# A change to a kernel

A Trainium2 kernel in raw Bass. Each change is traced through the code before it is run; then its result is given, and at the end why.

## The inputs

From the reference program:

~~~python
D_MODEL = 1024
BATCH = 1
SEQ = 256
DEPTH = 2
HEAD_DIM = 64
ROPE_THETA = 10000.0
Q_BLOCK = 128
LN_EPS = 1e-5
ALPHA = (2 * DEPTH) ** 0.25
BETA = (8 * DEPTH) ** -0.25
DIL_PATTERNS = ((128, 1), (512, 4), (2048, 16))
A_GROUPS = len(DIL_PATTERNS)
A_HEADS_PER_GROUP = 4
A_HEADS = A_GROUPS * A_HEADS_PER_GROUP
A_QKV = 3 * A_HEADS * HEAD_DIM
A_OUT = A_HEADS_PER_GROUP * HEAD_DIM
B_Q_HEADS = 8
B_KV_HEADS = 2
B_GROUP = B_Q_HEADS // B_KV_HEADS
B_Q = B_Q_HEADS * HEAD_DIM
B_KV = 3 * 2 * B_KV_HEADS * HEAD_DIM
B_GATE = 3 * B_Q_HEADS
CMP_STRIDE = 16
CMP_LEN = 2 * CMP_STRIDE
CMP_HIDDEN = 256
SLC_BLOCK = 64
SLC_TOPK = 8
WIN = 512
D_IN = A_QKV + B_Q + B_KV + B_GATE + 2 * D_MODEL
MEM_LEN = 256
X_HEADS = 4
X_DIM = X_HEADS * HEAD_DIM
D_FF = 2816
CONV_W = 3
kernel_name = 'hybrid_dilated_nsa_deepnorm_decoder'
_drawn_inputs = setup_inputs
def setup_inputs(seed: int = 0) -> dict:
    key = jax.random.key(seed)
    ks = jax.random.split(key, 23)
    D = D_MODEL
    L = DEPTH
    return {
        'x': _normal(ks[0], (BATCH, SEQ, D), 1.0),
        'mem': _normal(ks[1], (BATCH, MEM_LEN, D), 1.0),
        'w_in': _normal(ks[2], (L, D, D_IN), D ** -0.5),
        'cmp_pos': _normal(ks[3], (L, 2, CMP_LEN, HEAD_DIM), 0.02),
        'cmp_w1': _normal(ks[4], (L, 2, CMP_LEN * HEAD_DIM, CMP_HIDDEN), (CMP_LEN * HEAD_DIM) ** -0.5),
        'cmp_b1': _normal(ks[5], (L, 2, CMP_HIDDEN), 0.01),
        'cmp_w2': _normal(ks[6], (L, 2, CMP_HIDDEN, HEAD_DIM), CMP_HIDDEN ** -0.5),
        'w_branch_a': _normal(ks[7], (L, A_OUT, D), A_OUT ** -0.5),
        'w_branch_b': _normal(ks[8], (L, B_Q, D), B_Q ** -0.5),
        'w_mix_out': _normal(ks[9], (L, D, D), BETA * D ** -0.5),
        'ln1_g': 1.0 + _normal(ks[10], (L, D), 0.02),
        'ln1_b': _normal(ks[11], (L, D), 0.02),
        'w_xq': _normal(ks[12], (L, D, X_DIM), D ** -0.5),
        'w_xkv': _normal(ks[13], (L, D, 2 * X_DIM), D ** -0.5),
        'w_xo': _normal(ks[14], (L, X_DIM, D), BETA * X_DIM ** -0.5),
        'ln2_g': 1.0 + _normal(ks[15], (L, D), 0.02),
        'ln2_b': _normal(ks[16], (L, D), 0.02),
        'w_up': _normal(ks[17], (L, D, 2 * D_FF), D ** -0.5),
        'conv_w': _normal(ks[18], (L, CONV_W, 2 * D_FF), CONV_W ** -0.5),
        'conv_b': _normal(ks[19], (L, 2 * D_FF), 0.01),
        'w_down': _normal(ks[20], (L, D_FF, D), BETA * D_FF ** -0.5),
        'ln3_g': 1.0 + _normal(ks[21], (L, D), 0.02),
        'ln3_b': _normal(ks[22], (L, D), 0.02),
    }
def setup_inputs(seed=0):
    import zlib
    import numpy as np
    out = dict(_drawn_inputs(seed))
    spreads = {}
    factors = {'cmp_pos': 34.401, 'cmp_b1': 64.0, 'conv_b': 8.0}
    for name, (base, spread) in spreads.items():
        noise = np.random.default_rng([zlib.crc32(name.encode()), seed]).standard_normal(out[name].shape)
        drawn = base * np.exp(spread * noise) if base else spread * noise
        out[name] = jnp.asarray(drawn.astype(out[name].dtype))
    for name, factor in factors.items():
        out[name] = (out[name] * factor).astype(out[name].dtype)
    return out
~~~

## The kernel

This version passes the check below. Parts that the changes do not touch are left out, as marked.

~~~python
from contextlib import ExitStack
import numpy as np
import concourse.bass as bass
from concourse import mybir
F32 = mybir.dt.float32
F32R = mybir.dt.float32r
BF16 = mybir.dt.bfloat16
I32 = mybir.dt.int32
ACT = mybir.ActivationFunctionType
ALU = mybir.AluOpType
AX = mybir.AxisListType
P = 128
D = 1024
S = 256
TT = S // P
DEPTH = 2
HD = 64
KT = D // P
A_GROUPS, A_HPG = 3, 4
DIL = ((128, 1), (512, 4), (2048, 16))
BQ_HEADS, BKV_HEADS = 8, 2
# ... lines 22 to 32 left out
N_BG = 3 * BQ_HEADS
COL_GATE = COL_BG + N_BG
UNIT = 2048
# ... lines 36 to 42 stand in the diff
            u += [("cmp", kv, half) for kv in (0, 1) for half in (0, 1)]
# ... lines 44 to 71 stand in the diff
def groups_until(kind):
    n = 0
# ... lines 74 to 76 left out
            if other == kind:
                return n
# ... lines 79 to 85 stand in the diff
F_ID, F_COS, F_SIN, F_BD, F_KC, F_KS, F_END = 0, 128, 256, 384, 392, 456, 520
B_ID, B_A0, B_A1, B_B0, B_B1, B_C, B_END = 0, 128, 512, 1280, 1408, 1664, 1696
T_CONV, T_CB, T_POS, T_B1, T_END = 0, 132, 176, 208, 212
def shape_constants():
    half = HD // 2
# ... lines 91 to 97 left out
    for tt in range(TT):
# ... lines 99 to 107 left out
    for tt, at_a, at_b in ((0, B_A0, B_B0), (1, B_A1, B_B1)):
# ... lines 109 to 118 left out
def hybrid_decoder_kernel(nc, w, const_f, const_b, out):
    with ExitStack() as ctx:
        def sb(name, shape, dt=F32):
            return ctx.enter_context(nc.sbuf_tensor(name, shape, dt))
        def sem(name):
            return ctx.enter_context(nc.semaphore(name))
        raw = sb("raw", [P, RAW, UNIT])
# ... lines 126 to 128 left out
        hT_hi = sb("hT_hi", [P, KT, S], F32R)
        hT_lo = sb("hT_lo", [P, KT, S], F32R)
        memT_hi = sb("memT_hi", [P, KT, S], F32R)
        memT_lo = sb("memT_lo", [P, KT, S], F32R)
        cf = sb("cf", [P, F_END])
        cb = sb("cb", [P, B_END], BF16)
        ptab = sb("ptab", [P, T_END])
        w2 = sb("w2", [P, 2, 2, HD])
        hid = sb("hid", [P, 2, 2, BQ_HEADS, 16])
        kcT = sb("kcT", [P, 16])
        cs = sb("cs", [P, BQ_HEADS, 16])
        bgt = sb("bgt", [P, TT, N_BG])
        stat = sb("stat", [P, 4, 64])
        coef = sb("coef", [P, 64])
# ... lines 143 to 156 left out
        mem_n = arena_0("mem_n", [P, TT, D], 0)
        arena_1 = arena("arena_1", 16384)
        staging = arena_1("staging", [P, 2, TT, 512], 0)
        rope_a = arena_1("rope_a", [P, TT, 512], 8192)
        rope_b = arena_1("rope_b", [P, TT, 512], 12288)
        xv = arena_1("xv", [P, 2, S], 0)
        probT = arena_1("probT", [P, 2, 768], 3072)
        y = arena_1("y", [P, TT, 768], 9216)
        conv_y = arena_1("conv_y", [P, 2, 2, 2, S], 0)
        gelu_a = arena_1("gelu_a", [P, 2, S], 8192)
        hidf = arena_1("hidf", [P, 2, S], 10240)
        arena_2 = arena("arena_2", 16384)
        gates = arena_2("gates", [P, 4, TT, 512], 0)
        cmpx = arena_2("cmpx", [P, TT, 4, 2, HD], 0)
        xT2 = arena_2("xT2", [P, 4, S], 4096)
        blk_hi = arena_2("blk_hi", [P, 2, 16, 2 * NBLK], 8192, F32R)
        blk_lo = arena_2("blk_lo", [P, 2, 16, 2 * NBLK], 12288, F32R)
        vcbd = arena_2("vcbd", [P, BQ_HEADS, HD], 8192)
        kcn = arena_2("kcn", [16, 4, P], 10240)
        vcn = arena_2("vcn", [P, HD], 12288)
# ... lines 177 to 186 left out
        const_staged = arena_3("const_staged", [P, B_END], 0)
# ... lines 188 to 193 left out
        prm_b = arena_3("prm_b", [4, P], 12288 + 3072)
        va = sb("va", [P, TT, 768])
        bv = sb("bv", [P, TT, 2, P])
        swT = sb("swT", [P, 2, S])
        xkT = sb("xkT", [P, 2, S])
        ps = ctx.enter_context(nc.psum_tensor("ps", [P, 8, 512], F32))
        flat = ps[:, :, :].rearrange("p b n -> p (b n)")
        ident = cf[:, F_ID:F_ID + P]
        identb = cb[:, B_ID:B_ID + P]
        const_loaded = sem("const_loaded")
        masks_loaded = sem("masks_loaded")
        cb_ready = sem("cb_ready")
        x_loaded = [sem(f"x_loaded{i}") for i in range(TT)]
        mem_loaded = sem("mem_loaded")
        raw_loaded = [sem(f"raw_loaded{i}") for i in range(RAW)]
        hi_split = sem("hi_split")
        lo_split = sem("lo_split")
        unit_used = sem("unit_used")
# ... lines 212 to 215 left out
        z_evac = sem("z_evac")
        zt_turned = sem("zt_turned")
        zt_evac = sem("zt_evac")
        roped = sem("roped")
        hid_zeroed = sem("hid_zeroed")
        blkf_ready = sem("blkf_ready")
# ... lines 222 to 238 left out
        xkv_ready = sem("xkv_ready")
# ... lines 240 to 266 left out
        def unit_view(t, slot, name):
            kind = name[0]
            if kind == "bg":
                return t[:, slot, 0:KT * N_BG].rearrange("p (k n) -> p k n", k=KT)
            k = {"z": 4, "gate": 4, "wb": 4, "xkv": 4, "mix": 4, "wa": 2, "xo": 2, "down": 2}.get(kind, 8)
            return t[:, slot, :].rearrange("p (k n) -> p k n", k=k)
        def unit_source(layer, name):
            kind = name[0]
            if kind in ("z", "gate"):
                col = 512 * name[1] + (COL_GATE if kind == "gate" else 0)
                src = w["w_in"][layer, 512 * name[2]:512 * (name[2] + 1), col:col + 512]
            elif kind == "bg":
                src = w["w_in"][layer, :, COL_BG:COL_BG + N_BG]
            elif kind == "cmp":
                src = w["cmp_w1"][layer, name[1], 1024 * name[2]:1024 * (name[2] + 1), :]
            elif kind == "wa":
                src = w["w_branch_a"][layer, :, :]
            elif kind == "wb":
                src = w["w_branch_b"][layer, :, 512 * name[1]:512 * (name[1] + 1)]
            elif kind == "xkv":
                src = w["w_xkv"][layer, 512 * name[1]:512 * (name[1] + 1), :]
            elif kind == "mix":
                src = w["w_mix_out"][layer, 512 * name[2]:512 * (name[2] + 1), 512 * name[1]:512 * (name[1] + 1)]
            elif kind == "xq":
                src = w["w_xq"][layer, :, :]
            elif kind == "xo":
                src = w["w_xo"][layer, :, :]
            elif kind == "ua":
                src = w["w_up"][layer, :, 256 * name[1]:256 * (name[1] + 1)]
            elif kind == "ug":
                src = w["w_up"][layer, :, FF + 256 * name[1]:FF + 256 * (name[1] + 1)]
            else:
                src = w["w_down"][layer, 256 * name[1]:256 * (name[1] + 1), :]
            return src.rearrange("(k p) n -> p k n", p=P)
        def item_width(tt):
            return P * (tt + 1)
        def item_rows(item):
            kind, heads, tt = item
            return 1 if kind == "A" else 2 * len(heads) if kind == "B" else BQ_HEADS
# ... lines 306 to 311 stand in the diff
            return 1024 * (1 + i % 2)
        TURNED, OUT = 6 * 512, 7 * 512 + 256
        block = ctx.enter_context(nc.Block())
        @block.sync
        def _(sp):
            def load_x(tt):
# ... lines 318 to 335 stand in the diff
            sp.wait_ge(out_stored, 16 * TT)
        @block.gpsimd
        def _(pool):
            pool.memset(hid[:, :, :, :, :], 0.0).then_inc(hid_zeroed, 1)
            for layer in range(DEPTH):
                if layer:
                    pool.wait_ge(x_evac, layer * PER["x"])
                t = w["conv_w"][layer].rearrange("i (t p) -> t i p", p=P)
                pool.dma_start(prm_c[:, 0:3, :], t).then_inc(prm_loaded, 16)
# ... lines 345 to 348 left out
                t = w["cmp_b1"][layer].rearrange("v (m p) -> (v m) p", p=P)
                pool.dma_start(prm_b[:, :], t).then_inc(prm_loaded, 16)
                t = w["cmp_w2"][layer].rearrange("v (m p) d -> p v m d", p=P)
                pool.dma_start(w2[:, :, :, :], t).then_inc(prm_loaded, 16)
                for k, (g, b) in enumerate((("ln1_g", "ln1_b"), ("ln2_g", "ln2_b"), ("ln3_g", "ln3_b"))):
                    if k == 0:
                        pool.wait_ge(probT_done, NI * (layer + 1))
                    else:
                        pool.wait_ge(ln_done, layer * PER["ln"] + 4 * k)
                    pool.dma_start(gb[:, 0, :], w[g][layer:layer + 1, :].partition_broadcast(P)).then_inc(gb_loaded, 16)
                    pool.dma_start(gb[:, 1, :], w[b][layer:layer + 1, :].partition_broadcast(P)).then_inc(gb_loaded, 16)
        @block.scalar
# ... lines 361 to 378 stand in the diff
                               ps[:, bank, :].rearrange("p (t n) -> p t n", n=P),
# ... lines 380 to 386 stand in the diff
                hT_high(g, 4 + g, hT_hi, 4 * (g % 2), g // 2)
            for layer in range(DEPTH):
                base = layer * PER["z_evac"]
                zt = layer * PER["zt"]
                group = [0]
                def turn_evac(place):
                    for kind in Z_GROUPS.get(place, ()):
                        for tt in range(TT if kind in TWO else 1):
                            act.wait_ge(zt_turned, zt + group[0] + 1)
                            bank = ps[:, 4 + group[0] % 4, :].rearrange("p (t n) -> p t n", n=P)
                            cols = slice(tt * P, (tt + 1) * P)
# ... lines 398 to 401 left out
                            elif kind == "bq":
                                last = act.copy(bqT[:, :, cols], bank)
                            elif kind == "sw":
                                last = act.copy(swT[:, :, cols], bank[:, 0:2, :])
                            elif kind == "hid":
                                kv = tt
                                for m in (0, 1):
                                    src = ps[:, 4 + group[0] % 4, 2 * NBLK * m:2 * NBLK * (m + 1)].rearrange("p (g n) -> p g n", g=2)
                                    dst = hid[:, kv, m, 0:BKV_HEADS, 0:NBLK]
                                    if kv == 1:
                                        dst = hid[:, kv, m, :, 0:NBLK].rearrange("p (g r) n -> p g r n", g=2)
# ... lines 413 to 418 left out
                            elif kind == "kct":
                                last = act.copy(kcT[:, 0:NBLK], bank[:, 0, 0:NBLK])
                            else:
                                last = act.copy(qkT[:, 4 * kind:4 * kind + 4, cols], bank)
                            last.then_inc(zt_evac, 1)
                            group[0] += 1
                if layer == 0:
                    act.wait_ge(hid_zeroed, 1)
                for place, c in enumerate(Z_PLACES):
                    if c == "cmp":
                        ahead(layer, ("cmp", 1, 1))
                        used(layer, ("cmp", 1, 1))
                        act.copy(hidn[:, :, :], ps[0:2 * NBLK, 0:2, 0:CMP_HID]).then_inc(z_evac, 1)
# ... lines 432 to 436 left out
                    if place in STAGING_FREE:
                        act.wait_ge(zt_turned, zt + STAGING_FREE[place])
# ... lines 439 to 458 left out
                    last.then_inc(z_evac, 1)
                    turn_evac(place - 1)
                    if place == 1:
                        act.wait_ge(prm_turned, layer + 1)
                        act.copy(ptab[:, :], ps[:, 4, 0:T_END]).then_inc(ptab_ready, 1)
                    if place == 1 and layer == 0:
                        act.wait_ge(masks_loaded, 16)
                        act.copy(cb[:, :], const_staged[:, :]).then_inc(cb_ready, 1)
                        for g in range(4):
                            hT_high(4 + g, 4 + (g + 1) % 4, memT_hi, 4 * (g % 2), g // 2)
                    if place == 2:
                        act.wait_ge(blkf_ready, 2 * (layer + 1))
                        act.copy(blk_hi[:, :, :, :], blkf[:, :, :, :]).then_inc(blk_hi_ready, 1)
                ahead(layer, ("bg",))
                used(layer, ("bg",))
                act.activation(bgt[:, :, :], ps[:, 0:2, 0:N_BG], ACT.Tanh, scale=0.5).then_inc(z_evac, 1)
# ... lines 475 to 493 left out
                def outputs_high(g):
# ... lines 495 to 516 stand in the diff
                            used(layer, ("gate", q // 4, 1))
                            act.activation(gates[:, q // 4, :, :], ps[:, 0:2, :], ACT.Tanh, scale=0.5).then_inc(z_evac, 1)
# ... lines 519 to 529 left out
                def queries(tt):
# ... lines 531 to 535 left out
                    act.copy(xq_n[:, tt, :], ps[:, 4 + 2 * tt, 0:S]).then_inc(xqn_ready, 1)
# ... lines 537 to 552 left out
                layer_norm_high(layer, 0, 1)
                x_exponentials(1)
# ... lines 555 to 567 stand in the diff
                        ahead(layer, (name, it))
                        used(layer, (name, it))
# ... lines 570 to 584 left out
                    if it >= 2:
                        used(layer, ("down", it - 2))
                    act.copy(hid_hi[:, it % 2, :, :], hidf[:, :, :]).then_inc(hid_hi_ready, 1)
# ... lines 588 to 594 stand in the diff
            done = [0]
# ... lines 596 to 599 left out
                ins.then_inc(dve_step, 1)
# ... lines 601 to 615 stand in the diff
                src = ps[:, bank, :].rearrange("p (t n) -> p t n", n=P)
                dve.wait_ge(hT_hi_ready, group + 1)
                if scale is None:
                    last = dve.tensor_tensor(lo[:, tile0:tile0 + 4, cols], src, high, ALU.subtract)
                else:
                    last = dve.scalar_tensor_tensor(out=lo[:, tile0:tile0 + 4, cols], in0=src, scalar=scale, in1=high,
                                                    op0=ALU.mult, op1=ALU.subtract)
                last.then_inc(hT_lo_ready, 1)
            def layer_norm(layer, k, tt, last_unit, between=None):
# ... lines 625 to 631 stand in the diff
                                                  in1=ps[:, 2 * tt + c, :], op0=ALU.mult, op1=ALU.add))
# ... lines 633 to 653 left out
                for e in range(8):
                    before = steps[0]
                    cols = slice(P * e, P * (e + 1))
# ... lines 657 to 661 left out
                for c in (0, 1):
                    cols = slice(512 * c, 512 * (c + 1))
                    dve.scalar_tensor_tensor(out=h[:, tt, cols], in0=h[:, tt, cols], scalar=r,
# ... lines 665 to 671 stand in the diff
                hT_low(g, 4 + g, hT_hi, hT_lo, 4 * (g % 2), g // 2)
            dve.wait_ge(const_loaded, 16)
            for layer in range(DEPTH):
                base = layer * PER["z_evac"]
                zt = layer * PER["zt"]
                def rope(place, n_heads):
                    dve.wait_ge(z_evac, base + place + 1)
                    if rope_count[0]:
                        dve.wait_ge(roped, rope_count[0])
# ... lines 681 to 701 left out
                    last.then_inc(roped, 1)
                for place, c in enumerate(Z_PLACES):
# ... lines 704 to 708 left out
                    if place == 2:
                        dve.wait_ge(ptab_ready, layer + 1)
                        dve.wait_ge(zt_evac, zt + groups_until("cmp"))
# ... lines 712 to 798 left out
                def outputs_low(g):
                    dve.wait_ge(yT_hi_ready, layer * PER["yt"] + g + 1)
# ... lines 801 to 806 left out
                for i, item in enumerate(ITEMS):
# ... lines 808 to 811 left out
                    if i == TURN_A:
# ... lines 813 to 822 stand in the diff
                        out_evac(i - 1)
# ... lines 824 to 846 left out
                out_evac(NI - 1)
                for g in (1, 2):
# ... lines 849 to 859 stand in the diff
                    dve.wait_ge(a_gated, 2 * (layer + 1))
# ... lines 861 to 869 left out
                def x_maximum(x):
                    mx, shift = xstat[:, 0, 2 * x:2 * x + 2], xstat[:, 1, 2 * x:2 * x + 2]
                    dve.wait_ge(x_scores, layer * PER["x"] + x + 1)
# ... lines 873 to 875 left out
                def x_probabilities(x):
# ... lines 877 to 882 left out
                    else:
                        dve.wait_ge(pv_done, NI * (layer + 1))
                    dve.tensor_copy(probT[:, x % 2, 0:512], ps[:, 4 + x % 2, :]).then_inc(x_probT, 1)
                def x_outputs(x):
                    tt, j = x // 2, x % 2
                    settle()
                    dve.wait_ge(x_pv, layer * PER["x"] + x + 1)
# ... lines 890 to 893 left out
                def xo_low(tt):
                    dve.wait_ge(xoT_hi_ready, layer * TT + tt + 1)
                    cols = slice(tt * P, (tt + 1) * P)
                    dve.tensor_tensor(xoT_lo[:, :, cols], ps[:, 4 * tt, 0:S].rearrange("p (t n) -> p t n", t=2),
                                      xoT_hi[:, :, cols].bitcast(F32), ALU.subtract).then_inc(xoT_lo_ready, 1)
# ... lines 899 to 911 left out
                x_outputs(2)
# ... lines 913 to 923 stand in the diff
                        ahead(layer, (name, it))
# ... lines 925 to 947 left out
                ahead(layer, ("down", FF_IT - 1))
                more = layer < DEPTH - 1
# ... lines 950 to 956 stand in the diff
            def product(dst, s_hi, s_lo, m_hi, m_lo, start, stop):
                pe.matmul(dst, s_hi, m_hi, start=start, stop=False, skip_group_check=True)
# ... lines 959 to 965 stand in the diff
                for b, src in enumerate(sources):
                    last = pe.transpose(ps[:, bank, b * P:(b + 1) * P], src, ident)
                last.then_inc(group_sem, 1)
            def turn_h(tt, half, bank):
                turn(hT_turned, bank, [h[:, tt, 512 * half + P * b:512 * half + P * (b + 1)] for b in range(4)])
# ... lines 971 to 977 stand in the diff
                    k = k_of + kk
                    for tt in tiles:
# ... lines 980 to 985 stand in the diff
                    layer_norm_turn(layer - 1, 2, tt)
# ... lines 987 to 991 left out
            for layer in range(DEPTH):
                base = layer * PER["z_evac"]
                zt = layer * PER["zt"]
                ht = HT0 + layer * PER["ht"]
# ... lines 996 to 998 left out
                def compression_turn(kind, kv, bank):
                    if kind == "hid":
                        pe.wait_ge(z_evac, base + Z_PLACES.index("cmp") + 1)
# ... lines 1002 to 1004 left out
                    elif kind == "cmp2":
                        pe.wait_ge(zt_evac, zt + groups_until("hid"))
# ... lines 1007 to 1018 left out
                def z_turn(place):
                    for kind in Z_GROUPS.get(place, ()):
                        for tt in range(TT if kind in TWO else 1):
                            bank = 4 + group[0] % 4
                            if group[0] == 0:
                                pe.wait_ge(ptab_ready, layer + 1)
                                if layer == 0:
                                    pe.wait_ge(hT_lo_ready, HT0)
# ... lines 1027 to 1090 left out
                def scores(i):
# ... lines 1092 to 1111 left out
                    elif kind == "B":
# ... lines 1113 to 1117 left out
                        for a, hd in enumerate(heads):
                            kv = hd // 4
# ... lines 1120 to 1135 left out
                def outputs_turn_y(g):
                    turn(yT_done, (6, 6, 7)[g], [y[:, tt, P * (2 * g + t):P * (2 * g + t + 1)] for t in (0, 1) for tt in range(TT)])
                def branch(name, tile0, n_tiles, col, bank0, tiles=range(4), token_tiles=range(TT)):
                    whi, wlo = take(layer, name)
                    for k in tiles[:n_tiles]:
                        for tt in token_tiles:
                            cols = slice(tt * P, (tt + 1) * P)
                            last = product(ps[:, bank0 + tt, :], yT_hi[:, tile0 + k, cols], yT_lo[:, tile0 + k, cols],
                                           whi[:, k, col:col + 512], wlo[:, k, col:col + 512], k == 0, k == n_tiles - 1)
                    return last
# ... lines 1146 to 1173 stand in the diff
                            pe.wait_ge(z_evac, base + BG_EVAC + c)
                        two = range(2 * (q % 2), 2 * (q % 2) + 2)
                        last = columns(layer, ("gate", c, half), two, 0, 512, 4 * half, 7)
                        if q % 2:
                            last.then_inc(unit_used, 1)
                def prob_turn(i):
                    pe.wait_ge(exp_done, layer * NI + i + 1)
                    if i == TURN_A:
                        pe.wait_ge(yT_lo_ready, layer * PER["yt"] + 1)
                    if i:
                        pe.wait_ge(probT_evac, layer * NI + i)
                    for b in range(item_blocks(ITEMS[i])):
                        if b == 4:
                            pe.wait_ge(o_evac, layer * NI + i)
                        last = pe.transpose(flat[:, TURNED + P * b:TURNED + P * (b + 1)], prob[:, i % 2, P * b:P * (b + 1)], ident)
                    last.then_inc(probT_done, 1)
                def values(i):
                    kind, heads, tt = ITEMS[i]
                    pe.wait_ge(probT_evac, layer * NI + i + 1)
                    if i:
                        pe.wait_ge(o_evac, layer * NI + i)
# ... lines 1195 to 1203 left out
                    elif kind == "B":
                        for a, hd in enumerate(heads):
                            kv = hd // 4
# ... lines 1207 to 1239 left out
                def mix(n, half, tt):
                    whi, wlo = take(layer, ("mix", n, half))
# ... lines 1242 to 1262 left out
                def queries(tt):
                    pe.wait_ge(hT_lo_ready, ht + 6 + 2 * tt)
                    whi, wlo = take(layer, ("xq",))
                    cols = slice(tt * P, (tt + 1) * P)
# ... lines 1267 to 1303 left out
                def output_product(tt):
                    pe.wait_ge(xoT_lo_ready, layer * TT + tt + 1)
                    whi, wlo = take(layer, ("xo",))
                    cols = slice(tt * P, (tt + 1) * P)
# ... lines 1308 to 1311 left out
                    last.then_inc(res_done if tt == 0 else unit_used, 1)
# ... lines 1313 to 1330 left out
                x_values(3)
                outputs_turn(1)
# ... lines 1333 to 1338 stand in the diff
                    pe.wait_ge(hid_lo_ready, layer * PER["ffn"] + it + 1)
                    whi, wlo = take(layer, ("down", it))
                    for tt in range(TT):
                        cols = slice(tt * P, (tt + 1) * P)
# ... lines 1343 to 1347 left out
                        if tt == 1:
                            last.then_inc(unit_used, 1)
# ... lines 1350 to 1355 stand in the diff
                        whi, wlo = take(layer, (name, it))
                        for j in (0, 1):
                            cols = slice(j * P, (j + 1) * P)
# ... lines 1359 to 1361 left out
                        last.then_inc(unit_used, 1)
# ... lines 1363 to 1365 left out
                if layer < DEPTH - 1:
                    pe.wait_ge(conv_done, PER["conv"] * (layer + 1))
# ... lines 1368 to 1382 left out
~~~

## The check

Each version is built for the chip and then run in the instruction-level simulator with its race detector on. The run must end, and the outputs must be finite and agree with the reference within bounds. A version can fail by a data race, a semaphore race, a deadlock, NaN or inf, wrong values, a read of memory that it has not written, or a refusal by the build. The simulator fills memory that was never written with NaN and refuses most reads of bytes that still belong to an earlier tile.

## Change 1, to the kernel above

~~~diff
--- before.py
+++ after.py
@@ -36,7 +36,7 @@
 RAW, SPLIT = 3, 4
 Z_PLACES = (4, 5, 0, 1, "cmp", 2, 3, 6)
 FF_IT = FF // 256
-def plan_units():
+def plan_units(layer):
     u = []
     for c in Z_PLACES:
         if c == "cmp":
@@ -44,28 +44,36 @@
         else:
             u += [("z", c, half) for half in (0, 1)]
     u += [("bg",)]
-    u += [("xkv", 0), ("xkv", 1)]
+    if layer == 0:
+        u += [("xkv", 0), ("xkv", 1)]
     u += [("gate", c, half) for c in range(4) for half in (0, 1)]
     u += [("wa",), ("wb", 0), ("wb", 1)]
     u += [("mix", n, half) for half in (0, 1) for n in (0, 1)]
     u += [("xq",), ("xo",)]
+    u = [(layer, name) for name in u]
+    if layer < DEPTH - 1:
+        u += [(layer + 1, ("xkv", half)) for half in (0, 1)]
     for it in range(FF_IT):
-        u += [("ua", it), ("ug", it)]
+        u += [(layer, ("ua", it)), (layer, ("ug", it))]
         if it:
-            u += [("down", it - 1)]
-    u += [("down", FF_IT - 1)]
-    return u
-UNITS = plan_units()
+            u += [(layer, ("down", it - 1))]
+    return u + [(layer, ("down", FF_IT - 1))]
+UNITS = [unit for layer in range(DEPTH) for unit in plan_units(layer)]
 NU = len(UNITS)
-UNIT_AT = {name: i for i, name in enumerate(UNITS)}
+UNIT_AT = {unit: i for i, unit in enumerate(UNITS)}
 ITEMS = [("A", h, tt) for h in range(A_HPG) for tt in range(TT)]
 ITEMS += [("C", None, tt) for tt in range(TT)]
 ITEMS += [("B", (2 * p, 2 * p + 1), 0) for p in range(BQ_HEADS // 2)]
 ITEMS += [("B", (h,), 1) for h in range(BQ_HEADS)]
 NI = len(ITEMS)
-FIRST_GATE = 4
 TURN_A = 12
-assert FIRST_GATE + 16 == NI - 2
+FILL_WA = NI - 2
+def first_gate(layer):
+    return 4 if layer == 0 else 2
+def gate_quarter(layer, i):
+    q = i - first_gate(layer)
+    return q if 0 <= q < 16 else None
+assert first_gate(0) + 16 <= FILL_WA and TURN_A > 2 * A_HPG
 Z_GROUPS = {1: ["cmp", "bq"], 2: [0], 3: [1], 4: ["hid"], 5: [2, "cmp2"], 6: ["kct"], 7: ["sw"]}
 TWO = ("cmp", "bq", "hid", "sw", 0, 1, 2)
 Z_T = sum(2 if kind in TWO else 1 for v in Z_GROUPS.values() for kind in v)
@@ -79,7 +87,7 @@
 STAGING_FREE = {2: groups_until("bq"), 3: groups_until("bq"), 5: groups_until(1), 7: groups_until(2)}
 ROPES_BEFORE = {"bq": 2, 0: 3, 1: 4, 2: 5, "sw": 6}
 BG_EVAC = len(Z_PLACES) + 1
-PER = dict(unit=NU, z_evac=BG_EVAC + 4, zt=Z_T, roped=6, item=NI, yt=3, ht=16, ln=12, conv=2 * FF_IT, ffn=FF_IT, x=4)
+PER = dict(z_evac=BG_EVAC + 4, zt=Z_T, roped=6, item=NI, yt=3, ht=16, ln=12, conv=2 * FF_IT, ffn=FF_IT, x=4)
 HT0 = 8
 def start_group(layer):
     return HT0 + layer * PER["ht"] - 4 if layer else 0
@@ -306,6 +314,8 @@
         def item_blocks(item):
             kind, heads, tt = item
             return 1 if kind == "C" else 3 * (tt + 1) if kind == "A" else 4
+        def turned_bank(k, tt):
+            return 0 if (k, tt) == (1, 1) else 4 + 2 * tt
         def stat_column(i):
             return sum(item_rows(x) for x in ITEMS[:i])
         def score_at(i):
@@ -318,18 +328,16 @@
                 sp.dma_start(h[:, tt, :], w["x"][0, tt * P:(tt + 1) * P, :]).then_inc(x_loaded[tt], 16)
             load_x(0)
             sp.dma_start(cf[:, :], const_f).then_inc(const_loaded, 16)
-            for layer in range(DEPTH):
-                for u, name in enumerate(UNITS):
-                    n = layer * NU + u
-                    if n >= RAW:
-                        sp.wait_ge(lo_split, n - RAW + 1)
-                    if n == 1:
-                        load_x(1)
-                    if n == 7:
-                        sp.dma_start(const_staged[:, :], const_b).then_inc(masks_loaded, 16)
-                    if n == 5:
-                        sp.dma_start(mem_n[:, :, :], w["mem"][0].rearrange("(t p) d -> p t d", p=P)).then_inc(mem_loaded, 16)
-                    sp.dma_start(unit_view(raw, n % RAW, name), unit_source(layer, name)).then_inc(raw_loaded[n % RAW], 16)
+            for n, (layer, name) in enumerate(UNITS):
+                if n >= RAW:
+                    sp.wait_ge(lo_split, n - RAW + 1)
+                if n == 1:
+                    load_x(1)
+                if n == 7:
+                    sp.dma_start(const_staged[:, :], const_b).then_inc(masks_loaded, 16)
+                if n == 5:
+                    sp.dma_start(mem_n[:, :, :], w["mem"][0].rearrange("(t p) d -> p t d", p=P)).then_inc(mem_loaded, 16)
+                sp.dma_start(unit_view(raw, n % RAW, name), unit_source(layer, name)).then_inc(raw_loaded[n % RAW], 16)
             for tt in range(TT):
                 sp.wait_ge(ln_done, DEPTH * PER["ln"] - 2 * TT + 2 * tt + 2)
                 sp.dma_start(out[0, tt * P:(tt + 1) * P, :], h[:, tt, :]).then_inc(out_stored, 16)
@@ -361,18 +369,18 @@
         def _(act):
             done = [0]
             def split_through(n):
-                while done[0] <= n and done[0] < DEPTH * NU:
+                while done[0] <= n and done[0] < NU:
                     k = done[0]
                     act.wait_ge(raw_loaded[k % RAW], 16 * (k // RAW + 1))
                     if k >= SPLIT:
                         act.wait_ge(unit_used, k - SPLIT + 1)
-                    size = KT * N_BG if UNITS[k % NU] == ("bg",) else UNIT
+                    size = KT * N_BG if UNITS[k][1] == ("bg",) else UNIT
                     act.copy(w_hi[:, k % SPLIT, 0:size], raw[:, k % RAW, 0:size]).then_inc(hi_split, 1)
                     done[0] += 1
             def ahead(layer, name):
-                split_through(layer * NU + UNIT_AT[name] + SPLIT - 1)
+                split_through(UNIT_AT[layer, name] + SPLIT - 1)
             def used(layer, name):
-                act.wait_ge(unit_used, layer * NU + UNIT_AT[name] + 1)
+                act.wait_ge(unit_used, UNIT_AT[layer, name] + 1)
             def hT_high(group, bank, dst, tile0, tt, scale=1.0):
                 act.wait_ge(hT_turned, group + 1)
                 act.activation(dst[:, tile0:tile0 + 4, tt * P:(tt + 1) * P],
@@ -380,7 +388,7 @@
                                ACT.Identity, scale=scale).then_inc(hT_hi_ready, 1)
             def layer_norm_high(layer, k, tt):
                 for half in (0, 1):
-                    hT_high(HT0 + layer * PER["ht"] + 4 * (k + 1) + 2 * tt + half, 4 + 2 * tt + half, hT_hi, 4 * half, tt)
+                    hT_high(HT0 + layer * PER["ht"] + 4 * (k + 1) + 2 * tt + half, turned_bank(k, tt) + half, hT_hi, 4 * half, tt)
             for g in range(4):
                 if g == 2:
                     split_through(2)
@@ -495,22 +503,24 @@
                     act.wait_ge(yT_done, layer * PER["yt"] + g + 1)
                     act.copy(yT_hi[:, 2 * g:2 * g + 2, :],
                              ps[:, (6, 6, 7)[g], :].rearrange("p (t n) -> p t n", t=2)).then_inc(yT_hi_ready, 1)
+                def memory_out(layer, bank):
+                    used(layer, ("xkv", 1))
+                    act.copy(xkT[:, :, :], ps[:, bank, :].rearrange("p (t n) -> p t n", t=2))
+                    act.copy(xv[:, :, :], ps[:, bank + 1, :].rearrange("p (t n) -> p t n", t=2)).then_inc(xkv_ready, 1)
                 exponentials(0)
                 for i in range(NI):
                     if i + 1 < NI:
                         exponentials(i + 1)
-                    if i < FIRST_GATE:
-                        ahead(layer, ("xkv", i // 2))
-                        if i == FIRST_GATE - 1:
-                            used(layer, ("xkv", 1))
-                            act.copy(xkT[:, :, :], ps[:, 0, :].rearrange("p (t n) -> p t n", t=2))
-                            act.copy(xv[:, :, :], ps[:, 1, :].rearrange("p (t n) -> p t n", t=2)).then_inc(xkv_ready, 1)
-                    elif i >= FIRST_GATE + 16:
+                    if i == TURN_A:
+                        outputs_high(0)
+                    q = gate_quarter(layer, i)
+                    if layer == 0 and i < first_gate(0):
+                        ahead(0, ("xkv", i // 2))
+                        if i == first_gate(0) - 1:
+                            memory_out(0, 0)
+                    elif i >= FILL_WA:
                         ahead(layer, ("wa",))
-                    else:
-                        q = i - FIRST_GATE
-                        if i == TURN_A:
-                            outputs_high(0)
+                    elif q is not None:
                         if q % 2 == 0:
                             ahead(layer, ("gate", q // 4, q // 2 % 2))
                         if q % 4 == 3:
@@ -555,13 +565,18 @@
                 queries(1)
                 x_exponentials(2)
                 x_exponentials(3)
+                ahead(layer, ("xo",))
                 for tt in range(TT):
                     act.wait_ge(xoT_done, layer * TT + tt + 1)
                     act.copy(xoT_hi[:, :, tt * P:(tt + 1) * P],
                              ps[:, 4 * tt, 0:S].rearrange("p (t n) -> p t n", t=2)).then_inc(xoT_hi_ready, 1)
-                ahead(layer, ("xo",))
-                for tt in range(TT):
-                    layer_norm_high(layer, 1, tt)
+                if layer < DEPTH - 1:
+                    ahead(layer + 1, ("xkv", 0))
+                layer_norm_high(layer, 1, 0)
+                if layer < DEPTH - 1:
+                    ahead(layer + 1, ("xkv", 1))
+                    memory_out(layer + 1, 6)
+                layer_norm_high(layer, 1, 1)
                 for it in range(FF_IT):
                     cn, fn = layer * PER["conv"] + 2 * it, layer * PER["ffn"] + it
                     for ag, name in enumerate(("ua", "ug")):
@@ -588,7 +603,7 @@
                 ahead(layer, ("down", FF_IT - 1))
                 if layer < DEPTH - 1:
                     layer_norm_high(layer, 2, 0)
-                    split_through(NU * (layer + 1) + SPLIT - 1)
+                    ahead(layer + 1, ("z", Z_PLACES[0], 0))
                     layer_norm_high(layer, 2, 1)
         @block.vector
         def _(dve):
@@ -601,15 +616,15 @@
             def settle():
                 dve.wait_ge(dve_step, steps[0])
             def split_through(n):
-                while done[0] <= n and done[0] < DEPTH * NU:
+                while done[0] <= n and done[0] < NU:
                     k = done[0]
                     dve.wait_ge(hi_split, k + 1)
-                    size = KT * N_BG if UNITS[k % NU] == ("bg",) else UNIT
+                    size = KT * N_BG if UNITS[k][1] == ("bg",) else UNIT
                     dve.tensor_tensor(w_lo[:, k % SPLIT, 0:size], raw[:, k % RAW, 0:size],
                                       w_hi[:, k % SPLIT, 0:size].bitcast(F32), ALU.subtract).then_inc(lo_split, 1)
                     done[0] += 1
             def ahead(layer, name):
-                split_through(layer * NU + UNIT_AT[name] + SPLIT - 1)
+                split_through(UNIT_AT[layer, name] + SPLIT - 1)
             def hT_low(group, bank, hi, lo, tile0, tt, scale=None):
                 cols = slice(tt * P, (tt + 1) * P)
                 high = hi[:, tile0:tile0 + 4, cols].bitcast(F32)
@@ -625,7 +640,7 @@
                 if tt == 0:
                     dve.wait_ge(res_done, 3 * layer + k + 1)
                 else:
-                    dve.wait_ge(unit_used, layer * NU + UNIT_AT[last_unit] + 1)
+                    dve.wait_ge(unit_used, UNIT_AT[layer, last_unit] + 1)
                 for c in (0, 1):
                     cols = slice(512 * c, 512 * (c + 1))
                     step(dve.scalar_tensor_tensor(out=h[:, tt, cols], in0=h[:, tt, cols], scalar=ALPHA,
@@ -665,7 +680,7 @@
                                              in1=gb[:, 1, cols], op0=ALU.mult, op1=ALU.add).then_inc(ln_done, 1)
             def layer_norm_low(layer, k, tt):
                 for half in (0, 1):
-                    hT_low(HT0 + layer * PER["ht"] + 4 * (k + 1) + 2 * tt + half, 4 + 2 * tt + half, hT_hi, hT_lo, 4 * half, tt)
+                    hT_low(HT0 + layer * PER["ht"] + 4 * (k + 1) + 2 * tt + half, turned_bank(k, tt) + half, hT_hi, hT_lo, 4 * half, tt)
             for g in range(4):
                 if g == 2:
                     split_through(2)
@@ -813,10 +828,10 @@
                         outputs_low(0)
                     if i == NI - 1:
                         ahead(layer, ("wa",))
-                    if i % 2 and i < FIRST_GATE:
+                    q = gate_quarter(layer, i)
+                    if layer == 0 and i % 2 and i < first_gate(0):
                         ahead(layer, ("xkv", i // 2))
-                    elif i % 2 and i < FIRST_GATE + 16:
-                        q = i - FIRST_GATE
+                    elif i % 2 and q is not None:
                         ahead(layer, ("gate", q // 4, q // 2 % 2))
                     if i:
                         settle()
@@ -849,11 +864,11 @@
                     outputs_low(g)
                 dve.wait_ge(wa_done, layer + 1)
                 gate_a(0)
-                dve.wait_ge(unit_used, layer * NU + UNIT_AT[("wa",)] + 1)
+                dve.wait_ge(unit_used, UNIT_AT[layer, ("wa",)] + 1)
                 gate_a(1)
                 for n in (0, 1):
                     ahead(layer, ("wb", n))
-                    dve.wait_ge(unit_used, layer * NU + UNIT_AT[("wb", n)] + 1)
+                    dve.wait_ge(unit_used, UNIT_AT[layer, ("wb", n)] + 1)
                     step(dve.scalar_tensor_tensor(out=gates[:, 2 + n, :, :], in0=gates[:, 2 + n, :, :], scalar=1.0,
                                                   in1=ps[:, 4 + 2 * n:6 + 2 * n, :], op0=ALU.add, op1=ALU.mult))
                     settle()
@@ -913,11 +928,14 @@
                 xo_low(0)
                 x_outputs(3)
                 xo_low(1)
+                ahead(layer, ("xo",))
                 layer_norm(layer, 1, 0, None)
                 layer_norm(layer, 1, 1, ("xo",))
                 for tt in range(TT):
                     layer_norm_low(layer, 1, tt)
-                ahead(layer, ("xo",))
+                if layer < DEPTH - 1:
+                    ahead(layer + 1, ("xkv", 0))
+                    ahead(layer + 1, ("xkv", 1))
                 for it in range(FF_IT):
                     cn, fn = layer * PER["conv"] + 2 * it, layer * PER["ffn"] + it
                     for ag, name in enumerate(("ua", "ug")):
@@ -950,7 +968,7 @@
                 layer_norm(layer, 2, 0, None)
                 layer_norm(layer, 2, 1, ("down", FF_IT - 1), (lambda: layer_norm_low(layer, 2, 0)) if more else None)
                 if more:
-                    split_through(NU * (layer + 1) + SPLIT - 1)
+                    ahead(layer + 1, ("z", Z_PLACES[0], 0))
                     layer_norm_low(layer, 2, 1)
         @block.tensor
         def _(pe):
@@ -959,7 +977,7 @@
                 pe.matmul(dst, s_hi, m_lo, start=False, stop=False, skip_group_check=True)
                 return pe.matmul(dst, s_lo, m_hi, start=False, stop=stop, skip_group_check=True)
             def take(layer, name):
-                n = layer * NU + UNIT_AT[name]
+                n = UNIT_AT[layer, name]
                 pe.wait_ge(lo_split, n + 1)
                 return unit_view(w_hi, n % SPLIT, name), unit_view(w_lo, n % SPLIT, name)
             def turn(group_sem, bank, sources):
@@ -971,7 +989,7 @@
             def layer_norm_turn(layer, k, tt):
                 for half in (0, 1):
                     pe.wait_ge(ln_done, layer * PER["ln"] + 4 * k + 2 * tt + half + 1)
-                    turn_h(tt, half, 4 + 2 * tt + half)
+                    turn_h(tt, half, turned_bank(k, tt) + half)
             def columns(layer, name, halves, bank0, width, k_of, k_stop, tiles=range(TT)):
                 whi, wlo = take(layer, name)
                 for kk in halves:
@@ -980,6 +998,19 @@
                         cols = slice(tt * P, (tt + 1) * P)
                         last = product(ps[:, bank0 + tt, 0:width], hT_hi[:, k, cols], hT_lo[:, k, cols],
                                        whi[:, kk, :], wlo[:, kk, :], k == 0, k == k_stop)
+                return last
+            def memory_product(layer, half, tiles, bank):
+                whi, wlo = take(layer, ("xkv", half))
+                for kk in tiles:
+                    k = 4 * half + kk
+                    for j in (0, 1):
+                        cols = slice(j * P, (j + 1) * P)
+                        product(ps[:, bank, S * j:S * (j + 1)], whi[:, kk, cols], wlo[:, kk, cols],
+                                memT_hi[:, k, :], memT_lo[:, k, :], k == 0 and j == 0, k == 7)
+                    for j in (0, 1):
+                        cols = slice(j * P, (j + 1) * P)
+                        last = product(ps[:, bank + 1, S * j:S * (j + 1)], memT_hi[:, k, cols], memT_lo[:, k, cols],
+                                       whi[:, kk, S:2 * S], wlo[:, kk, S:2 * S], k == 0 and j == 0, k == 7)
                 return last
             def input_turn(layer, tt):
                 if layer:
@@ -1146,28 +1177,18 @@
                 def filler(i):
                     if i == 0:
                         pe.wait_ge(z_evac, base + BG_EVAC)
-                    if i < FIRST_GATE:
-                        whi, wlo = take(layer, ("xkv", i // 2))
-                        for kk in range(2 * (i % 2), 2 * (i % 2) + 2):
-                            k = 4 * (i // 2) + kk
-                            for j in (0, 1):
-                                cols = slice(j * P, (j + 1) * P)
-                                product(ps[:, 0, S * j:S * (j + 1)], whi[:, kk, cols], wlo[:, kk, cols],
-                                        memT_hi[:, k, :], memT_lo[:, k, :], k == 0 and j == 0, k == 7)
-                            for j in (0, 1):
-                                cols = slice(j * P, (j + 1) * P)
-                                last = product(ps[:, 1, S * j:S * (j + 1)], memT_hi[:, k, cols], memT_lo[:, k, cols],
-                                               whi[:, kk, S:2 * S], wlo[:, kk, S:2 * S], k == 0 and j == 0, k == 7)
+                    if i == TURN_A:
+                        outputs_turn_y(0)
+                    q = gate_quarter(layer, i)
+                    if layer == 0 and i < first_gate(0):
+                        last = memory_product(0, i // 2, range(2 * (i % 2), 2 * (i % 2) + 2), 0)
                         if i % 2:
                             last.then_inc(unit_used, 1)
-                    elif i == NI - 2:
+                    elif i == FILL_WA:
                         pe.wait_ge(z_evac, base + PER["z_evac"])
                         branch(("wa",), 0, 2, 0, 0).then_inc(wa_done, 1)
-                    elif i < NI - 2:
-                        q = i - FIRST_GATE
+                    elif q is not None:
                         c, half = q // 4, q // 2 % 2
-                        if i == TURN_A:
-                            outputs_turn_y(0)
                         if q == 0:
                             pe.wait_ge(xkv_ready, layer + 1)
                         elif q % 4 == 0:
@@ -1333,6 +1354,8 @@
                 output_product(0)
                 output_product(1)
                 for tt in range(TT):
+                    if layer < DEPTH - 1:
+                        memory_product(layer + 1, tt, range(4), 6).then_inc(unit_used, 1)
                     layer_norm_turn(layer, 1, tt)
                 pe.wait_ge(hT_lo_ready, ht + 12)
                 def down(it):
@@ -1350,6 +1373,8 @@
                         elif it == FF_IT - 1:
                             last.then_inc(res_done, 1)
                 for it in range(FF_IT):
+                    if it == 1 and layer < DEPTH - 1:
+                        pe.wait_ge(xkv_ready, layer + 2)
                     for ag, name in enumerate(("ua", "ug")):
                         if it >= 2:
                             pe.wait_ge(conv_done, layer * PER["conv"] + 2 * (it - 2) + ag + 1)
~~~

### Trace

1. Hunks in order.
- `plan_units(layer)`: `xkv` of layer 1 moves into layer 0's stream, between `xo` and `ua 0`. `UNITS` becomes one list keyed (layer, name).
- `first_gate`, `gate_quarter`, `FILL_WA`: layer 1's gates start at item 2. `PER["unit"]` is removed.
- `turned_bank`: (k, tt) = (1, 1) uses banks 0 and 1 instead of 6 and 7.
- SP: one flat loop over `raw`, `raw_loaded`, `lo_split`.
- ACT: new indices; `layer_norm_high` bank; `memory_out` writes `xkT` and `xv` and increments `xkv_ready`; item loop; `xo` split moved earlier; layer 1's memory evacuated from banks 6 and 7 before the FFN.
- DVE: new indices, `xo` split earlier, `xkv` splits after the norms.
- PE: `memory_product`, filler, two products before the norm turns, a wait on `xkv_ready` at `it == 1`.

2. Are the unit counts consistent? With `CMP` giving four units, each layer keeps every unit once, and `xkv` of layer 1 sits at positions xo+1 and xo+2, followed by `ua 0`, `ug 0`, `ua 1`, `ug 1`, `down 0`. PE consumes `xo` (increment in `output_product(1)`), then xkv 0, xkv 1 (one increment each from `.then_inc(unit_used, 1)`), then ua 0. Issue order matches the list, so each threshold `UNIT_AT[...] + 1` names the intended unit. `start`'s call `ahead(layer + 1, ("z", Z_PLACES[0], 0))` gives the first unit of layer 1 plus 3, as before.

3. Can the split chain deadlock? ACT and DVE both call `ahead(layer, ("xo",))` before xo is needed downstream: this covers xo, xkv 0, xkv 1, ua 0. For ua 0 (index xo+3) ACT wants `unit_used` ≥ xo, which is all units through xq, already issued by `queries`. `ahead` for xkv 0 adds ug 0: it wants xo used, and raw slot reload wants `lo_split` through xkv 0, which the DVE has given by its xo call. `ahead` for xkv 1 adds ua 1: it wants xkv 0 used, which PE issues before the first norm turn, and raw wants ua 0 split, also done. `memory_out` waits for xkv 1, which PE issues after `layer_norm_turn(0, 1, 0)`; that turn needs only DVE's `ln_done`. DVE's second norm waits on xo only. The chain drains.

4. PSUM banks at the new place. Does the turn of tt=1 into banks 0 and 1 hit a pending reader? `layer_norm` reads `ps[:, 2 * tt + c, :]`, so tt=0 reads 0, 1. The turn waits for tt=1's `ln_done`, which follows tt=0's norm on DVE. FFN products begin after `pe.wait_ge(hT_lo_ready, ht + 12)`, hence after the DVE subtracts the turned banks. Closed. Banks 6 and 7 hold memory products; bank 6 was read by `queries(1)` long before. The attention readers of banks 6 and 7 and the `ua` bank numbers are in lines left out; the wait at `it == 1` indicates the first reuse there, and it asks `xkv_ready` ≥ 2, which the second `memory_out` gives.

5. `first = k == 0 and j == 0` in `memory_product`: each of banks 6 and 7 gets one clearing matmul, and the other half column finds clear bits and overwrites, as the Trainium skill's PSUM page states for disjoint columns. K runs 0 to 7 over two calls, and no other matmul into 6 or 7 comes between, since tt=0's turn uses banks 4 and 5. Closed.

6. Item loop, layer 1: NI = 8 + 2 + 4 + 8 = 22, FILL_WA = 20. Trips i = 0, 1 do nothing; i = 2 gives q = 0 with `pe.wait_ge(xkv_ready, 2)`, already met; i = 12 gives q = 10 and the yT turn first on PE and ACT; i = 17 gives q = 15; i = 18, 19 idle; i = 20 is `wa`. DVE splits at odd i: q = 1, 3, ..., 15, within ACT's even-q calls. Gate quarter 2 is evacuated at i = 13 onto arena_2 byte 8192 where `vcbd` lives; the C items are i = 8 and 9, so their values precede. Closed on the printed indices.

7. Who owns the destination bytes of `memory_out` until they are read? `xkT = sb("xkT", ...)` has its own storage. `xv = arena_1("xv", [P, 2, S], 0)` occupies arena_1 bytes 0 to 2048, and no hunk moves it. In layer 0 the write comes at item 3, after staging is spent, and `x_values` follows before the FFN: sound. For layer 1 the write now comes before layer 0's FFN loop. Next users of the same bytes: `conv_y = arena_1("conv_y", [P, 2, 2, 2, S], 0)`, 8192 bytes, whose first quarter is bytes 0 to 2048, is filled by the FFN; then `staging = arena_1("staging", [P, 2, TT, 512], 0)`, also bytes 0 to 8192, is filled by layer 1's z places. Does anything write `xv` again before layer 1's `x_values`? The layer 1 item loop has `if layer == 0 and i < first_gate(0)` around the only other `memory_out`, and `if layer < DEPTH - 1` excludes the late one. Nothing does. So layer 1's cross-attention multiplies its probabilities by remnants of staging data instead of the memory values.

8. Would a race be reported first on those bytes? ACT writes `xv`, then issues `layer_norm_high(layer, 1, 1)`, whose `hT_hi_ready` reaches DVE, whose `hT_lo_ready` PE awaits (`ht + 12`) before ua 0. The Trainium skill's PSUM page calls the ScalarE queue strict FIFO, and engine-attached increments fire on completion. Conv writes depend on ua 0, so they follow the `xv` write. The old reads of `xv` by layer 0's `x_values` precede PE's memory products, which `memory_out` awaits through `unit_used`. The overwrites in layer 1 precede `x_values` along the z, score and probability chain. The accesses are ordered; only the content is wrong.

9. NaN or an unwritten read? The bytes have been written, with finite conv or staging values, and arenas alias by design, so the read delivers finite numbers.

10. Weighing: the queue, bank and count changes hold where printed; the overwritten `xv` is certain on every schedule and corrupts layer 1's cross-attention output, then ln2, FFN and the final result. The forecast is that the run ends and the comparison with the reference fails.

Verdict before the run: it gives wrong values (chance of passing: 4 in 100).

### Result

The version read memory that it had not written, or went out of bounds.

~~~text
RuntimeError: Attempt to read data for sbuf tensor xv_56 (id: 37) accessed memory that's potentially conflicting with
  - staging_53 (line 159, 
~~~

## Trying a fix

Step 7 found the fault: layer 1's early `memory_out` fills `xv`, whose bytes `staging` then retakes before `x_values`. The message names exactly `xv_56` and `staging_53` and is cut after that. Step 9 wrongly expected finite numbers. Once layer 1's products end, `memT_lo` is dead, so it can hold those values.

~~~diff
--- before.py
+++ after.py
@@ -138,5 +138,4 @@
         hT_lo = sb("hT_lo", [P, KT, S], F32R)
         memT_hi = sb("memT_hi", [P, KT, S], F32R)
-        memT_lo = sb("memT_lo", [P, KT, S], F32R)
         cf = sb("cf", [P, F_END])
         cb = sb("cb", [P, B_END], BF16)
@@ -169,4 +168,8 @@
         rope_b = arena_1("rope_b", [P, TT, 512], 12288)
         xv = arena_1("xv", [P, 2, S], 0)
+        arena_m = arena("arena_m", 8192)
+        memT_lo = arena_m("memT_lo", [P, KT, S], 0, F32R)
+        xv_late = arena_m("xv_late", [P, 2, S], 0)
+        xv_of = (xv, xv_late)
         probT = arena_1("probT", [P, 2, 768], 3072)
         y = arena_1("y", [P, TT, 768], 9216)
@@ -507,5 +510,5 @@
                     used(layer, ("xkv", 1))
                     act.copy(xkT[:, :, :], ps[:, bank, :].rearrange("p (t n) -> p t n", t=2))
-                    act.copy(xv[:, :, :], ps[:, bank + 1, :].rearrange("p (t n) -> p t n", t=2)).then_inc(xkv_ready, 1)
+                    act.copy(xv_of[layer][:, :, :], ps[:, bank + 1, :].rearrange("p (t n) -> p t n", t=2)).then_inc(xkv_ready, 1)
                 exponentials(0)
                 for i in range(NI):
@@ -1025,4 +1028,5 @@
                 zt = layer * PER["zt"]
                 ht = HT0 + layer * PER["ht"]
+                xv = xv_of[layer]
                 input_turn(layer, 0)
                 pe.wait_ge(hT_lo_ready, start_group(layer) + 2)
~~~

`memory_out` waits for `xkv` 1, the last reader of `memT_lo`, before it writes `xv_late`; no printed line writes those bytes again, and the tensor engine waits for `xkv_ready` 2. The SBUF total stays the same, because `arena_m` replaces 8192 bytes. The risks are the unprinted `arena` helper, `x_values` (likely reading `xv` as a closure name in the tensor block), and a later fault that the first one hid. Chance of passing: 83 in 100.

The patched version passed the check.

The run confirms that `xv_late` in `arena_m` cures the refused read (not run on a chip), with the early memory products kept and no wait added. The call of `arena` and the `x_values` reading rest on left-out lines. The patch holds only while `DEPTH` is 2: a third layer would need `memT_lo` after the write. Storage of its own beside `xkT` would be another place, at 2048 bytes per partition, if that can be made to fit.

## Why change 1 failed

The deciding rule comes from the check: it refuses most reads of bytes that still belong to an earlier tile, even when every access is ordered.

In the kernel before the change the same arena line was safe, because every layer wrote `xv` in its own item loop, at `if i == FIRST_GATE - 1:`, after that layer's staging was spent. A chip would be harmed too: by the code, layer 1 would multiply by staging remnants (not run).

The trace in hindsight. Step 9 went wrong. It says "The bytes have been written, with finite conv or staging values, and arenas alias by design, so the read delivers finite numbers." It tested only for unwritten memory and assumed that a read through an aliased view is accepted, although the check as printed excludes that. The read is refused before any value is compared. Step 10's forecast and the verdict of wrong values rest on that step.

Smaller slips: step 2 speaks of "`start`'s call", but the call stands at the end of the layer loops of ACT and DVE. In step 3, for `ua 1` the raw reload needs the split through `xkv 1`, not `ua 0`; that is also met, so its conclusion stands. Step 8's order agrees with the result not being a race.

To carry over. When a change moves a write to an arena view earlier, or its last read later, list every other view of those bytes that is written between that write and that read. If one is, and the checker tracks which tile owns the bytes, for most reads expect a refused read rather than wrong values.
